# A change to a kernel

A Trainium2 kernel in raw Bass. Each change is traced through the code before it is run; then its result is given, and at the end why.

## The inputs

From the reference program:

~~~python
D_MODEL = 1024
BATCH = 1
SEQ = 512
DEPTH = 1
DEC_BATCH = 8
DEC_SEQ = 4
PAST_LEN = 4096
PAGE_SIZE = 128
W_MIX = 512
N_BRANCH = 4
RG_BLOCKS = 8
RG_BLOCK = W_MIX // RG_BLOCKS
RG_CONV = 4
RG_C = 8.0
CONF_CONV = 31
POOL_WINDOWS = (2, 4, 8, 16)
POOL_GROUPS = len(POOL_WINDOWS)
POOL_GW = W_MIX // POOL_GROUPS
POOL_BUF = max(POOL_WINDOWS) - 1
SC_CONV = 3
D_FF = -(-8 * D_MODEL // (3 * 256)) * 256
IN_COLS = 8 * W_MIX + N_BRANCH * D_MODEL
ALPHA = (2 * DEPTH) ** 0.25
BETA = (8 * DEPTH) ** -0.25
LN_EPS = 1e-5
kernel_name = "hybrid_rglru_conformer_pool_shortconv_decode_step"
~~~

The reference program's inputs, by name, type and shape:

~~~text
x_prompt: float32 [1, 512, 1024]
x_sample: float32 [8, 4, 1024]
state_rglru_h: float32 [1, 8, 512]
state_rglru_conv: float32 [1, 8, 3, 512]
state_conformer_conv: float32 [1, 8, 30, 512]
state_pool: float32 [1, 8, 15, 512]
state_shortconv: float32 [1, 8, 2, 512]
w_in: float32 [1, 1024, 8192]
rg_conv_w: float32 [1, 4, 512]
rg_conv_b: float32 [1, 512]
rg_w_a: float32 [1, 8, 64, 64]
rg_b_a: float32 [1, 512]
rg_w_x: float32 [1, 8, 64, 64]
rg_b_x: float32 [1, 512]
rg_lambda: float32 [1, 512]
cf_conv_w: float32 [1, 31, 512]
cf_conv_b: float32 [1, 512]
cf_ln_g: float32 [1, 512]
cf_ln_b: float32 [1, 512]
pool_w: float32 [1, 4, 128, 128]
pool_scale: float32 [1, 512]
sc_conv_w: float32 [1, 3, 512]
w_branch: float32 [1, 4, 512, 1024]
w_out: float32 [1, 1024, 1024]
ln1_g: float32 [1, 1024]
ln1_b: float32 [1, 1024]
w_ff_gate: float32 [1, 1024, 2816]
w_ff_up: float32 [1, 1024, 2816]
w_ff_down: float32 [1, 2816, 1024]
ln2_g: float32 [1, 1024]
ln2_b: float32 [1, 1024]
~~~

## The kernel

This version passes the check below. Parts that the changes do not touch are left out, as marked.

~~~python
from contextlib import ExitStack
import concourse.bass as bass
from concourse import mybir
F32 = mybir.dt.float32
F32R = mybir.dt.float32r
ALU = mybir.AluOpType
ACT = mybir.ActivationFunctionType
ds = bass.ds
P = 128
D = 1024
W = 512
SEQ = 512
B, T = 8, 4
NT = SEQ + B * T
HALF = NT // 2
FF = 2816
KD, KW, KF = D // P, W // P, FF // P
RING = 4
# ... lines 19 to 64 left out
def build(nc, i_, o_):
    with ExitStack() as ctx:
        def sem(name):
            return ctx.enter_context(nc.semaphore(name))
        CH = NT * 4
# ... lines 70 to 88 left out
        raw = [new(f"raw{s}", [P, 8, P], F32) for s in range(RING)]
# ... lines 90 to 107 left out
        merged = at("merged", [P, KD, NT], F32, at_f)
        S = [at(f"scr{j}", [P, NT], F32, at_s + j * CH) for j in range(4)]
# ... lines 110 to 142 left out
        hid = at("hid", [P, KF, NT], F32, at_r + KF * CH)
# ... lines 144 to 158 left out
        KH = KD // 2
        SB = 4 * KH * HALF * 4
        x_sum = at("x_sum", [P, 4, KH, HALF], F32, at_r + SB)
        x_sum_lo = at("x_sum_lo", [P, 4, KH, HALF], F32R, at_r + SB)
        x_sum_hi = at("x_sum_hi", [P, 4, KH, HALF], F32R, at_r)
        WB = KH * P * 4
# ... lines 165 to 167 left out
        w_sum = [[at(f"w_sum{p}{j}", [P, KH, P], F32, at_w[p][j]) for j in range(3)] for p in range(2)]
        w_sum_lo = [[at(f"w_sum_lo{p}{j}", [P, KH, P], F32R, at_w[p][j]) for j in range(3)] for p in range(2)]
        w_sum_hi = [[at(f"w_sum_hi{p}{j}", [P, KH, P], F32R, at_w[p][3 + j]) for j in range(3)]
                    for p in range(2)]
        up_1, up_2, gate_1, gate_2, kept_1, kept_2, kept_5 = (
            at(n, [P, HALF], F32, at_s + j * HALF * 4) for j, n in enumerate(
                ("up_1", "up_2", "gate_1", "gate_2", "kept_1", "kept_2", "kept_5")))
        def nth(q, d, per=1):
            return q * per + d if isinstance(q, int) else q[0] * (2 * per) + (q[1] * per + d)
        def has(q, back):
            return not isinstance(q, int) or q >= back
        def landed(q):
            half = q // 2 if isinstance(q, int) else q[0] + q[1] // 2
            return half * 16 + 16 * (LANDED_Q + 1)
        def hidden(q):
            return q + 2 if isinstance(q, int) else q[0] * 2 + (q[1] + 2)
# ... lines 184 to 210 left out
        main = ctx.enter_context(nc.psum_tensor("main", [P, 4, 512], F32))
# ... lines 212 to 215 left out
        def slot(s):
            return main[:, 2 * s:2 * s + 2, 0:HALF]
# ... lines 218 to 225 left out
        def pr(buf, w, first, n=SEQ):
            return buf[:, first:first + n]
        def sa(buf, w, first, n=T, b0=0, b1=B):
            return steps(buf[:, w + SEQ:w + SEQ + B * (w + T)])[:, b0:b1, first:first + n]
# ... lines 230 to 240 left out
        raw_landed = [sem(f"raw_landed{s}") for s in range(RING)]
# ... lines 242 to 265 left out
        norm_ready, affine_ready, x1_hi_ready, x1_lo_ready = map(
            sem, ("norm_ready", "affine_ready", "x1_hi_ready", "x1_lo_ready"))
        hid_hi_ready, hid_lo_ready = map(sem, ("hid_hi_ready", "hid_lo_ready"))
        x_sum_ready, x_sum_hi_ready, x_sum_lo_ready = map(
            sem, ("x_sum_ready", "x_sum_hi_ready", "x_sum_lo_ready"))
        t1_ready, t2_ready, t3_ready, t4_ready = map(sem, ("t1_ready", "t2_ready", "t3_ready", "t4_ready"))
        t_hi_ready, t_lo_ready = sem("t_hi_ready"), sem("t_lo_ready")
        left_hi_ready, left_lo_ready = sem("left_hi_ready"), sem("left_lo_ready")
        right_hi_ready, right_lo_ready = sem("right_hi_ready"), sem("right_lo_ready")
        p1_done, p2_done, p3_done, p4_done, p5_done, p6_done, p7_done = (
# ... lines 276 to 302 left out
        def _(sp):
            nc.disable_value_cache = True
            def unit(u, s, src):
                if not (isinstance(u, int) and u < RING):
                    sp.wait_ge(w_lo_ready, u - (RING - 1))
                sp.dma_start(raw[s][:, 0:src.shape[1], :], src).then_inc(raw_landed[s], 16)
# ... lines 309 to 372 left out
            for q in range(2):
                sp.wait_ge(w_lo_ready, U_FF + 2 * q + 2)
                for j, w in enumerate((w_g, w_u)):
                    sp.dma_start(raw[2 * q + j][:, :, :], w[:, :, (q + 2) * P:(q + 3) * P])\
                      .then_inc(raw_landed[2 * q + j], 16)
            with sp.Fori(1, QUADS // 2) as i:
                for p in range(2):
                    sp.wait_ge(right_lo_ready, i * 2 + (p - 1))
                    for j, w in enumerate((w_g, w_u)):
                        sp.dma_start(raw[2 * p + j][:, :, :], w[:, :, ds(i * (2 * P) + (p + 2) * P, P)])\
                          .then_inc(raw_landed[2 * p + j], 16)
            for m in range(KD):
                k = 0
                for part, n in enumerate(DOWN_SPLIT):
# ... lines 387 to 389 left out
                    if j == 2 * RING:
                        sp.wait_ge(stored, 2 * 16)
                        sp.wait_ge(p4_done, QUADS)
# ... lines 393 to 408 left out
        def _(pool):
# ... lines 410 to 426 left out
            def lo(u, s, n):
                pool.wait_ge(w_hi_ready, u + 1)
                pool.tensor_tensor(w_lo[s][:, 0:n, :], raw[s][:, 0:n, :], w_hi[s][:, 0:n, :].bitcast(F32),
                                   ALU.subtract).then_inc(w_lo_ready, 1)
# ... lines 431 to 449 left out
            def window_mean(c):
# ... lines 451 to 457 left out
                link(pool.tensor_tensor(m[:, 0:SEQ], m[:, 0:SEQ], cin_pad[:, PAD_C:PAD_C + SEQ], ALU.subtract))
                pool.tensor_tensor(steps(m[:, SEQ:NT]), steps(m[:, SEQ:NT]), sa(cin_pad, PAD_C, PAD_C),
                                   ALU.subtract).then_inc(cin_used, 1)
                pool.wait_ge(cin_used, c + 2)
                after(link(pool.tensor_copy(Y_C[:, c, :], m[:, 0:NT])))
                pool.tensor_tensor(Y_C[:, c + KW, :], m[:, 0:NT], Y_C[:, c, :].bitcast(F32), ALU.subtract)\
                    .then_inc(yc_made, 1)
                pool.wait_ge(yc_made, c + 1)
            for c in range(KW):
                for j in range(8):
                    u = RING + 8 * c + j
                    lo(u, u % RING, 8 if u < U_MIX else (8, KW)[u % 2])
                    if c == 0 and j == 2:
                        pool.wait_ge(sm_hi_ready, 1)
                        pool.tensor_tensor(sm_lo[:, :, :], sm_raw[:, :, :], sm_hi[:, :, :].bitcast(F32),
                                           ALU.subtract).then_inc(sm_lo_ready, 1)
# ... lines 474 to 495 left out
            def lo_to(u, dst, src_hi, s):
                pool.wait_ge(w_hi_ready, u + 1)
                pool.tensor_tensor(dst[:, :, :], raw[s][:, :, :], src_hi[:, :, :].bitcast(F32),
                                   ALU.subtract).then_inc(w_lo_ready, 1)
            def x1_lo(h, k):
                cols = slice(h * HALF, (h + 1) * HALF)
                pool.wait_ge(x1_hi_ready, h * KD + k + 1)
                pool.tensor_tensor(x_lo[:, k, cols], merged[:, k, cols], x_hi[:, k, cols].bitcast(F32),
                                   ALU.subtract).then_inc(x1_lo_ready, 1)
# ... lines 505 to 527 left out
        def _(act):
            def hi(u, s):
# ... lines 530 to 532 left out
                act.wait_ge(raw_landed[s], count)
                act.activation(w_hi[s][:, :, :], raw[s][:, :, :], ACT.Copy).then_inc(w_hi_ready, 1)
            def u_quot(u, s):
                return (u - s) * (16 // RING) + 16
            def in_tile(idx, c, ahead=True):
# ... lines 538 to 542 left out
                if kind == B_VAL:
                    act.wait_ge(glu_made, c + 1)
                    act.activation(halves(b_val[:, :]), ps, ACT.Copy).then_inc(out_sem, 1)
                elif kind == B_GATE:
                    act.activation(halves(b_sig[:, :]), ps, ACT.Sigmoid).then_inc(out_sem, 1)
                elif kind == D_C:
                    act.activation(halves(d_c[:, :]), ps, ACT.Copy).then_inc(out_sem, 1)
                elif kind == D_B:
                    act.wait_ge(db_used, c + 1)
                    act.activation(halves(d_b[:, :]), ps, ACT.Copy).then_inc(out_sem, 1)
                elif kind in (C_IN, A_X):
# ... lines 554 to 558 left out
                    act.activation(buf[:, w:w + HALF], a, ACT.Copy)
                    act.activation(buf[:, w + HALF:w + SEQ], b[:, 0:SEQ - HALF], ACT.Copy)
                    act.activation(sa(buf, w, w), steps(b[:, SEQ - HALF:HALF]), ACT.Copy)\
                       .then_inc(out_sem, 1)
                elif kind == A_GATE:
                    act.activation(halves(agate[:, c, :]), ps, ACT.Copy).then_inc(out_sem, 1)
# ... lines 565 to 567 left out
            act.activation(x_hi[:, :, SEQ:NT], aux[:, 3, 0:256].rearrange("p (k n) -> p k n", k=KD),
                           ACT.Copy).then_inc(x_hi_ready, 1)
            hi(0, 0)
            for k in range(KD):
                act.wait_ge(turned, k + 2)
                bank = (main, aux)[k // 4]
                act.activation(x_hi[:, k, 0:SEQ], bank[:, k % 4, :], ACT.Copy).then_inc(x_hi_ready, 1)
# ... lines 575 to 579 left out
            for g in range(2):
                act.wait_ge(turned, KD + 3 + g)
                act.activation(confT[:, 2 * g:2 * g + 2, :],
                               aux[:, 1 + g, 0:480].rearrange("p (c n) -> p c n", c=2), ACT.Copy)\
                   .then_inc(conf_ready if g == 0 else tile_out[1], 1)
            act.wait_ge(turned, KD + 5)
            act.activation(poolT[:, :, :], aux[:, 3, 0:480].rearrange("p (c n) -> p c n", c=KW), ACT.Copy)\
# ... lines 587 to 590 left out
            act.activation(sm_hi[:, :, :], sm_raw[:, :, :], ACT.Copy).then_inc(sm_hi_ready, 1)
            def pack_tails(c):
                act.wait_ge(cin_used, c + 2)
                act.wait_ge(ax_used, c + 2)
                for (buf, w, n0, n1) in ((glu_pad, PAD_B, 0, 240), (cin_pad, PAD_C, 240, 360),
                                         (ax_pad, PAD_A, 360, 384), (dch_pad, PAD_D, 384, 400)):
                    ins = act.activation(steps(packed[:, n0:n1]), sa(buf, w, T, w), ACT.Copy)
                ins.then_inc(rows_packed, 1)
            def store_tails(c):
                act.wait_ge(tails_taken, c + 2)
                act.wait_ge(tails_stored, c * (9 * 16) + 1)
                act.activation(st_s[:, :], aux[0:120, 0, 0:3 * P], ACT.Copy)
                act.activation(st_p[:, :], aux[0:30, 1, 0:4 * P], ACT.Copy)
                act.activation(st_short[:, :], aux[0:40, 0, 3 * P:4 * P], ACT.Copy).then_inc(tails_out, 1)
# ... lines 605 to 630 left out
            def side(j):
                if j < KW:
                    act.wait_ge(side_done, j + 1)
                    act.activation(halves(pool_t[:, j, :]), aslot(j % 2), ACT.Copy,
                                   scale=miscT[:, j, V_PSC:V_PSC + 1]).then_inc(side_out, 1)
                    act.wait_ge(side_out, j + 1)
                    act.activation(Y_C[:, j, :], pool_t[:, j, :], ACT.Copy).then_inc(yc_ready, 1)
# ... lines 638 to 685 left out
            for q in range(1, 4):
                with act.Fori(1 if q == 1 else 0, KD // 2) as i:
                    pairs(q, i)
                if q == 2:
                    act.wait_ge(h_turned, 1)
                    act.activation(h_rows[:, :], aux[0:1 + B, 0, :], ACT.Copy).then_inc(h_copied, 1)
            def square(h, m):
                act.wait_ge(r_ready, h * KD + m + 1)
                part = merged[:, m, h * HALF:(h + 1) * HALF]
                if m == 0:
# ... lines 696 to 698 left out
                    act.activation(sum_r, part, ACT.Copy)
                    act.activation(sum_q, part, ACT.Square).then_inc(rsq_ready, 1)
                    return
                if m == 1 and h == 1:
                    act.wait_ge(stat_done, 1)
                elif h * (KD - 2) + m - 2 > 0:
                    act.wait_ge(sq_summed, h * (KD - 2) + m - 2)
                act.activation(rsq[m % 2][:, :], part, ACT.Square).then_inc(rsq_ready, 1)
            def std(h):
                act.wait_ge(var_ready, h + 1)
                act.activation(norm_row[h][1], norm_row[h][1], ACT.Sqrt).then_inc(std_ready, 1)
            def affine(h, chunks):
                def part(buf, k):
                    return buf[:, k, h * HALF:(h + 1) * HALF]
                def x1_hi(k):
                    act.wait_ge(affine_ready, h * KD + k + 1)
                    act.activation(part(x_hi, k), part(merged, k), ACT.Copy).then_inc(x1_hi_ready, 1)
                for k in chunks:
                    act.wait_ge(norm_ready, h * KD + k + 1)
                    act.activation(part(merged, k), part(merged, k), ACT.Identity, scale=lnT[:, k:k + 1],
                                   bias=lnT[:, 8 + k:9 + k]).then_inc(affine_ready, 1)
                    if k > chunks[0]:
                        x1_hi(k - 1)
                x1_hi(chunks[-1])
            for m in range(KD):
                if m < RING:
                    act.wait_ge(raw_landed[m], ((U_OUT + RING) // RING) * 16 + 16)
                    act.activation(wx_hi[m][:, :, :], raw[m][:, :, :], ACT.Copy).then_inc(w_hi_ready, 1)
                square(0, m)
            for m in range(KD):
                if m < RING:
                    act.wait_ge(unit_done, U_OUT + m + 1)
                    hi(U_FF + m, m)
                square(1, m)
                if m == 0:
# ... lines 734 to 744 stand in the diff
                    act.wait_ge(p2_done, nth(q, -1))
                else:
                    act.wait_ge(unit_done, U_FF + 2 * q + 1)
                act.activation(w_hi[2 * p][:, :, :], raw[2 * p][:, :, :], ACT.Copy).then_inc(left_hi_ready, 1)
            def right_high(q, p):
                act.wait_ge(t3_ready, nth(q, 1))
                if has(q, 2):
                    act.wait_ge(p7_done, nth(q, -1))
                else:
# ... lines 754 to 762 stand in the diff
                    act.wait_ge(c11_ready, nth(q, 0))
                act.activation(kept_1[:, :], main[:, p, 0:HALF], ACT.Copy).then_inc(kept_1_ready, 1)
            def keep_5(q, p):
                act.wait_ge(p5_done, nth(q, 1))
                if has(q, 1):
                    act.wait_ge(c22_ready, nth(q, 0))
                act.activation(kept_5[:, :], main[:, 2 + p, 0:HALF], ACT.Copy).then_inc(kept_5_ready, 1)
            def keep_2(q, p):
                act.wait_ge(p6_done, nth(q, 1))
                if has(q, 1):
                    act.wait_ge(c12_ready, nth(q, 0))
                act.activation(kept_2[:, :], main[:, p, 0:HALF], ACT.Copy).then_inc(kept_2_ready, 1)
            def silu_1(q):
                act.wait_ge(c11_ready, nth(q, 1))
                act.activation(gate_1[:, :], gate_1[:, :], ACT.Silu).then_inc(gate_1_ready, 1)
            def silu_2(q, p):
                act.wait_ge(p4_done, nth(q, 1))
                if has(q, 1):
                    act.wait_ge(hid_2_ready, nth(q, 0))
                act.activation(gate_2[:, :], main[:, p, 0:HALF], ACT.Silu).then_inc(gate_2_ready, 1)
            def hid_high(k):
                if k == KD:
                    act.wait_ge(p7_done, QUADS)
                if k >= 2:
                    act.wait_ge(hid_2_ready, k - 1)
                    act.wait_ge(hid_1_ready, k - 1)
                else:
                    act.wait_ge(tile_out[1], T_FF + k + 2)
                act.activation(h_hi(k), hid[:, k, :], ACT.Copy).then_inc(hid_hi_ready, 1)
            def quad(q, p, before, after):
                left_high(after, 1 - p)
                keep_1(q, p)
                sum_high(after, 1 - p, 0)
                keep_5(q, p)
                right_high(after, 1 - p)
                if has(q, 1):
                    silu_2(before, 1 - p)
                sum_high(after, 1 - p, 1)
# ... lines 801 to 817 stand in the diff
                quad(q, q % 2, q - 1, q + 1)
            with act.Fori(1, QUADS // 2 - 1) as i:
                for p in (1, 0):
                    o = 2 - p
                    quad((i, o), p, (i, o - 1), (i, o + 1))
            last = QUADS - 1
            for j in range(2):
                act.wait_ge((p2_done, p7_done)[j], last)
                hi(U_DOWN + j, j)
                if j == 0:
                    keep_1(last, 1)
                    hid_high(0)
            keep_5(last, 1)
            hid_high(1)
            silu_2(last - 1, 0)
            hid_high(2)
            hid_high(3)
            keep_2(last, 1)
            hid_high(4)
            hid_high(5)
            hid_high(6)
            silu_1(last)
            hid_high(7)
            for j in range(2, RING):
                act.wait_ge((p2_done, p7_done)[j - 2], QUADS)
                hi(U_DOWN + j, j)
                for k in range(KD + 5 * (j - 2), KD + 5 * (j - 1)):
                    hid_high(k)
            silu_2(last, 1)
            for k in range(KD + 10, KF):
                hid_high(k)
            def rows(m):
                act.wait_ge(rows_turned, m + 1)
                act.activation(r_tok[:, :, m * P:m * P + P],
                               aux[:, m % 2, :].rearrange("p (j n) -> p j n", j=NTILE), ACT.Copy)
                act.activation(rs_tok[:, m * P:m * P + P], aux[0:B * T, 2 + m % 2, 0:P], ACT.Copy)\
# ... lines 854 to 862 left out
            act.activation(r_tok[:, 0:2, D - P:D], aux[:, 1, 0:2 * P].rearrange("p (j n) -> p j n", j=2),
                           ACT.Copy).then_inc(rows_out, 1)
            for h, (j0, j1, j, cols) in enumerate(((0, 2, 1, slice(0, D)), (2, 5, 3, slice(D // 2, D)))):
                if h == 1:
                    act.wait_ge(rows_turned, KD + 1)
                    act.activation(r_tok[:, 2:4, D - P:D],
                                   aux[:, 1, 2 * P:4 * P].rearrange("p (j n) -> p j n", j=2), ACT.Copy)
                    act.activation(rs_tok[:, D - P:D], aux[0:B * T, 3, 0:P], ACT.Copy).then_inc(rows_out, 1)
# ... lines 871 to 878 left out
        def _(pe):
# ... lines 880 to 887 left out
            def unit(u, s, xs, ps_slot, first=True, last=True, n0=0, ready=None):
                pe.wait_ge(w_lo_ready, u + 1)
                n = len(xs)
                for k, (xh, xl) in enumerate(xs):
                    if ready:
                        pe.wait_ge(ready, n0 + k + 1)
                    for j, (w, x) in enumerate(((w_lo, xh), (w_hi, xl), (w_hi, xh))):
                        for h in range(2):
                            ps = slot(ps_slot) if isinstance(ps_slot, int) else ps_slot
                            mm = pe.matmul(ps[:, h, :], w[s][:, k, :],
                                           x[:, h * HALF:(h + 1) * HALF],
                                           start=(first and k == 0 and j == 0),
# ... lines 900 to 907 left out
            for j in range(SEQ // P):
                pe.wait_ge(x_landed[j], 16)
                for k in range(KD):
                    if j == 0 and k == KD - 1:
                        pe.wait_ge(x_lo_ready, 1)
                    bank = (main, aux)[k // 4]
# ... lines 914 to 1019 left out
            def half_unit(hi_w, lo_w, xs, bank, h, ready=None, n0=0, first=True, last=True, k0=0):
                cols = slice(h * HALF, (h + 1) * HALF)
                for k, (xh, xl) in enumerate(xs, k0):
                    if ready:
                        pe.wait_ge(ready, n0 + k + 1)
                    for j, (w, x) in enumerate(((lo_w, xh), (hi_w, xl), (hi_w, xh))):
                        mm = pe.matmul(bank, w[:, k, :], x[:, cols], start=(first and k == k0 and j == 0),
                                       stop=(last and k == k0 + len(xs) - 1 and j == 2))
                return mm
            def sums(h):
# ... lines 1030 to 1035 left out
                pe.matmul(b0, ones[:, :], merged[:, KD - 1, h * HALF:(h + 1) * HALF], start=False, stop=True)
# ... lines 1037 to 1042 left out
            for h in range(2):
                for m in range(KD):
# ... lines 1045 to 1050 left out
                    if step < RING:
                        half_unit(*w, xs[:KD - 1], main[:, step, 0:HALF], 0,
                                  ready=merged_ready if step == 0 else None, last=False)
                        if step == RING - 1:
                            pe.wait_ge(merged_ready, KD)
                            for j in range(RING):
                                half_unit(w_hi[j], w_lo[j], xs[KD - 1:], main[:, j, 0:HALF], 0,
                                          first=False, k0=KD - 1).then_inc(half_done, 1)
                        continue
                    half_unit(*w, xs, main[:, step % 4, 0:HALF], h)\
# ... lines 1061 to 1063 left out
            def ff_bank(j, h):
                return main[:, 2 * j + h, 0:HALF] if j < 2 else aux[:, 2 * h + j - 2, 0:HALF]
            for j in range(4):
                pe.wait_ge(w_lo_ready, U_FF + j + 1)
                if j < 2:
                    pe.wait_ge(r_ready, 2 * KD - 3 + 2 * j)
                else:
                    pe.wait_ge(norm_ready, KD)
                if j == 0:
                    half_unit(w_hi[j], w_lo[j], x_in[:KH], ff_bank(j, 0), 0, ready=x1_lo_ready, last=False)
                    sums(1)
                    half_unit(w_hi[j], w_lo[j], x_in[KH:], ff_bank(j, 0), 0, ready=x1_lo_ready,
                              first=False, k0=KH)
                else:
                    half_unit(w_hi[j], w_lo[j], x_in, ff_bank(j, 0), 0)
            pe.wait_ge(r_ready, 2 * KD)
            for k in range(KD):
                pe.wait_ge(x1_lo_ready, KD + k + 1)
                for j in range(2):
                    mm = half_unit(w_hi[j], w_lo[j], x_in[k:k + 1], ff_bank(j, 1), 1, first=(k == 0),
                                   last=(k == KD - 1), k0=k)
                    if k == KD - 1:
                        mm.then_inc(unit_done, 1)
            pe.wait_ge(norm_ready, 2 * KD)
            for j in range(2, 4):
                half_unit(w_hi[j], w_lo[j], x_in, ff_bank(j, 1), 1).then_inc(unit_done, 1)
            def block_x(k0, h):
                cols = slice(h * HALF, (h + 1) * HALF)
                return [(x_hi[:, k0 + k, cols], x_lo[:, k0 + k, cols]) for k in range(KH)]
            def sum_x(j):
                return [(x_sum_hi[:, j, k, :], x_sum_lo[:, j, k, :]) for k in range(KH)]
            def multiply(bank, hi_w, lo_w, k0, xs, first=False):
                for k, (xh, xl) in enumerate(xs):
                    for j, (w, x) in enumerate(((lo_w, xh), (hi_w, xl), (hi_w, xh))):
                        mm = pe.matmul(bank, w[:, k0 + k, :], x, start=(first and k == 0 and j == 0),
                                       stop=(k == KH - 1 and j == 2), skip_group_check=not first)
                return mm
# ... lines 1101 to 1107 stand in the diff
                sums_ = [(w_sum_hi[p][j], w_sum_lo[p][j]) for j in range(3)]
                pe.wait_ge(left_lo_ready, nth(q, 1))
                if has(q, 2):
# ... lines 1111 to 1117 stand in the diff
                else:
                    pe.wait_ge(tile_out[1], T_FF + 2)
                    pe.wait_ge(x_sum_lo_ready, 1)
                multiply(bank_c, *sums_[0], 0, sum_x(0), first=True).then_inc(p5_done, 1)
                if has(q, 1):
                    last_product(before, 1 - p)
                pe.wait_ge(t_lo_ready, nth(q, 2, 3))
                pe.wait_ge(kept_1_ready, nth(q, 1))
                if not has(q, 2):
                    pe.wait_ge(x_sum_lo_ready, 2)
                multiply(bank_a, *sums_[1], 0, sum_x(1)).then_inc(p6_done, 1)
                if has(q, 2):
# ... lines 1130 to 1136 stand in the diff
                    pe.wait_ge(x_sum_lo_ready, 4)
                multiply(bank_c, *right, KH, sum_x(2)).then_inc(p3_done, 1)
                pe.wait_ge(kept_2_ready, nth(q, 1))
                multiply(bank_a, *right, 0, sum_x(3)).then_inc(p7_done, 1)
            for q in range(3):
                quad(q, q % 2, q - 1)
            with pe.Fori(1, QUADS // 2 - 1) as i:
                for p in (1, 0):
                    quad((i, 2 - p), p, (i, 1 - p))
            quad(QUADS - 1, 1, QUADS - 2)
            def turn_rows(m):
                pe.wait_ge(r_ready, 2 * KD + m + 1)
                if m >= 2:
                    pe.wait_ge(rows_out, m - 1)
                r = S[m % 2]
                for j in range(NTILE):
                    pe.transpose(aux[:, m % 2, j * P:j * P + P], r[:, j * P:j * P + P], ident[:, :])
                pe.transpose(aux[0:B * T, 2 + m % 2, 0:P], r[:, SEQ:NT], ident[:, :]).then_inc(rows_turned, 1)
            pe.wait_ge(tile_out[1], T_DOWN + 1)
            for m in range(KD - 1):
                if m == 1:
                    pe.wait_ge(c12_ready, QUADS)
                elif m == 2:
                    pe.wait_ge(gate_2_ready, QUADS)
                if m >= 2:
                    pe.wait_ge(tile_out[m % 2], T_DOWN + m // 2 + 1)
                k = 0
                for part, n in enumerate(DOWN_SPLIT):
                    u = U_DOWN + 3 * m + part
                    unit(u, u % RING, [(h_hi(k + j), h_lo[:, k + j, :]) for j in range(n)],
                         down_slot(m), first=(part == 0), last=(part == 2), n0=k,
                         ready=hid_lo_ready if m == 0 else None)
                    if m == 0 and part == 0:
                        last_product(QUADS - 1, 1)
                    k += n
# ... lines 1172 to 1174 left out
            for h in range(2):
                k = 0
                for part, n in enumerate(DOWN_SPLIT):
# ... lines 1178 to 1180 left out
                    mm = half_unit(w_hi[u % RING], w_lo[u % RING],
                                   [(h_hi(k + j), h_lo[:, k + j, :]) for j in range(n)],
                                   main[:, 2 + h, 0:HALF], h, first=(part == 0), last=(part == 2))
# ... lines 1184 to 1204 left out
        def _(ve):
# ... lines 1206 to 1210 left out
            ve.tensor_tensor(x_lo[:, :, SEQ:NT], aux[:, 3, 0:256].rearrange("p (k n) -> p k n", k=KD),
                             x_hi[:, :, SEQ:NT].bitcast(F32), ALU.subtract).then_inc(x_lo_ready, 1)
            for k in range(KD):
                ve.wait_ge(x_hi_ready, k + 2)
                bank = (main, aux)[k // 4]
                ve.tensor_tensor(x_lo[:, k, 0:SEQ], bank[:, k % 4, :], x_hi[:, k, 0:SEQ].bitcast(F32),
                                 ALU.subtract).then_inc(x_lo_ready, 1)
# ... lines 1218 to 1261 left out
            def split(src, hi_ap, lo_ap):
                after(link(ve.tensor_copy(hi_ap, src)))
                return ve.tensor_tensor(lo_ap, src, hi_ap.bitcast(F32), ALU.subtract)
            def every(buf, w, taps):
                first = buf[:, w + SEQ:w + SEQ + B * (w + T)]
                return bass.AP(first.tensor, first.offset, [first.ap[0], [w + T, B], [1, T], [1, taps]])
            def per_tap(c, first, taps):
                v = miscT[:, c, first:first + taps]
# ... lines 1270 to 1293 left out
            for c in range(KW):
# ... lines 1295 to 1304 left out
                first = CONF_TAPS_0 if c == 0 else CONF_TAPS_1
                conformer_taps(c, range(0, first), taps_done)
# ... lines 1307 to 1319 left out
                conformer_taps(c, range(first, CONF_TAPS_2), taps_done)
# ... lines 1321 to 1337 left out
                ve.tensor_tensor(Y_A[:, c + KW, :], xc[:, c, :], Y_A[:, c, :].bitcast(F32), ALU.subtract)\
# ... lines 1339 to 1347 left out
            def product(q, i, mm):
# ... lines 1349 to 1352 left out
                if q == 0:
                    ve.tensor_tensor(halves(merged[:, m, :]), slot(1), halves(sig[mm][:, :]), ALU.mult)\
# ... lines 1355 to 1359 left out
                v = link(ve.tensor_tensor(merged[:, m, :], merged[:, m, :], prod[:, :], ALU.add))
                after(v)
                if q == 3:
                    split(merged[:, m, :], Y_C[:, m, :], Y_A[:, m, :]).then_inc(merged_ready, 1)
# ... lines 1364 to 1372 left out
            def recurrence(c):
# ... lines 1374 to 1385 left out
                ve.tensor_tensor(Y_A[:, c + KW, :], s_b[:, :], Y_A[:, c, :].bitcast(F32), ALU.subtract)\
                    .then_inc(ya_ready, 1)
                ve.wait_ge(ya_ready, c + 1)
            def statistics(n, mean, var, prod2, sem_out):
# ... lines 1390 to 1392 left out
                after(link(ve.scalar_tensor_tensor(halves(var[:, :]), aslot(1), 1.0 / n, halves(prod2[:, :]),
                                                   ALU.mult, ALU.subtract)))
# ... lines 1395 to 1397 left out
            for i in range(KD // 2):
# ... lines 1399 to 1402 left out
                if i == 1:
                    for c in range(KW):
                        ve.wait_ge(yc_ready, c + 1)
                        ve.tensor_tensor(Y_C[:, c + KW, :], pool_t[:, c, :], Y_C[:, c, :].bitcast(F32),
                                         ALU.subtract).then_inc(yc_split, 1)
            for q in range(1, 4):
# ... lines 1409 to 1415 left out
                with ve.Fori(0, KD // 2) as i:
                    ch.enter(i, (0, 2 + PER_REC, 2 + PER_B, 4)[q])
                    if q == 2:
                        t = bconv[:, i, :]
                        after(link(ve.tensor_tensor(t, t, b_mean[:, :], ALU.subtract)))
# ... lines 1421 to 1444 left out
            def residual_half(h, m):
                step, cols = h * KD + m, slice(h * HALF, (h + 1) * HALF)
                bank = main[:, step % 4, 0:HALF]
# ... lines 1448 to 1451 left out
                ve.scalar_tensor_tensor(merged[:, m, cols], x_hi[:, m, cols].bitcast(F32), ALPHA, bank,
                                        ALU.mult, ALU.add).then_inc(r_ready, 1)
                ve.wait_ge(r_ready, step + 1)
                if 1 <= m < KD - 1:
                    if m == 1:
                        ve.wait_ge(rsq_ready, h * KD + 1)
                    if m == KD - 2:
                        if h == 1:
                            ve.wait_ge(stat_done, 1)
                        ve.tensor_tensor(acc_r[:, :], sum_r, merged[:, m, cols], ALU.add).then_inc(acc_ready, 1)
                    else:
                        after(link(ve.tensor_tensor(sum_r, sum_r, merged[:, m, cols], ALU.add)))
            def add_square(h, m):
                ve.wait_ge(rsq_ready, h * KD + m + 1)
                out = acc_q[:, :] if m == KD - 2 else sum_q
                ve.tensor_tensor(out, sum_q, rsq[m % 2][:, :], ALU.add).then_inc(sq_summed, 1)
                ve.wait_ge(sq_summed, h * (KD - 2) + m)
            def half_statistics(h):
                ve.wait_ge(stat_done, h + 1)
                b0, b1 = norm_row[h]
                after(link(ve.tensor_scalar(mean_h[:, :], b0, 1.0 / D, None, ALU.mult)))
                after(link(ve.scalar_tensor_tensor(tmp_h[:, :], b0, 1.0 / D, mean_h[:, :], ALU.mult, ALU.mult)))
                after(link(ve.scalar_tensor_tensor(b1, b1, 1.0 / D, tmp_h[:, :], ALU.mult, ALU.subtract)))
                ve.tensor_scalar(b1, b1, 0.0, EPS, ALU.max, ALU.add).then_inc(var_ready, 1)
                after(link(ve.tensor_scalar(b0, b0, 1.0 / D, None, ALU.mult)))
            def inverse(h):
                ve.wait_ge(std_ready, h + 1)
                after(link(ve.reciprocal(norm_row[h][1], norm_row[h][1])))
            def normalise(h, chunks):
                def part(k):
                    return merged[:, k, h * HALF:(h + 1) * HALF]
                centred = link(ve.tensor_tensor(part(chunks[0]), part(chunks[0]), norm_row[h][0], ALU.subtract))
                for k in chunks:
                    now = centred
                    if k != chunks[-1]:
# ... lines 1487 to 1492 stand in the diff
                    add_square(0, m - 1)
            for m in range(KD):
                residual_half(1, m)
                if m >= 2:
                    add_square(1, m - 1)
                if m == 0:
                    half_statistics(0)
                elif m <= 4:
# ... lines 1501 to 1507 stand in the diff
            ch.flush()
            def ff_product(f, up_slot):
                ve.wait_ge(tile_out[0], T_FF + f + 2)
# ... lines 1511 to 1538 stand in the diff
                                 ALU.subtract).then_inc(left_lo_ready, 1)
            def right_low(q, p):
                s_ = 2 * p + 1
# ... lines 1542 to 1551 stand in the diff
                if has(q, 1):
                    ve.wait_ge(hid_1_ready, nth(q, 0))
                ve.tensor_tensor(gate_1[:, :], aux[:, p, 0:HALF], kept_1[:, :], ALU.add).then_inc(c11_ready, 1)
            def add_12(q, p):
                ve.wait_ge(p3_done, nth(q, 1))
                ve.wait_ge(kept_2_ready, nth(q, 1))
                ve.tensor_tensor(up_1[:, :], main[:, 2 + p, 0:HALF], kept_2[:, :], ALU.add).then_inc(c12_ready, 1)
            def add_22(q, p):
                ve.wait_ge(p7_done, nth(q, 1))
                ve.wait_ge(kept_5_ready, nth(q, 1))
                if has(q, 1):
                    ve.wait_ge(hid_2_ready, nth(q, 0))
                ve.tensor_tensor(up_2[:, :], main[:, p, 0:HALF], kept_5[:, :], ALU.add).then_inc(c22_ready, 1)
# ... lines 1565 to 1582 stand in the diff
                    hidden_2(before)
                last_sum(after_, 1 - p)
                sum_low(after_, 1 - p, 1)
                right_low(after_, 1 - p)
# ... lines 1587 to 1619 stand in the diff
            with ve.Fori(1, QUADS // 2 - 1) as i:
                for p in (1, 0):
                    o = 2 - p
                    quad((i, o), p, (i, o - 1), (i, o + 1))
            def hid_low(k):
                ve.wait_ge(hid_hi_ready, k + 1)
                ve.tensor_tensor(h_lo[:, k, :], hid[:, k, :], h_hi(k).bitcast(F32), ALU.subtract)\
                  .then_inc(hid_lo_ready, 1)
            last = QUADS - 1
            add_22(last - 1, 0)
            hidden_1(last - 1)
            hid_low(0)
            hid_low(1)
            hidden_2(last - 1)
            for k in range(2, 6):
                hid_low(k)
            add_11(last, 1)
            hid_low(6)
            add_12(last, 1)
            hid_low(7)
            add_22(last, 1)
            hidden_1(last)
            for k in range(KD, KD + 10):
                hid_low(k)
            hidden_2(last)
            for k in range(KD + 10, KF):
                hid_low(k)
            def row_statistics(m):
                ve.wait_ge(rows_out, m + 1)
                for j in range(NTILE):
                    link(ve.bn_stats(bn[:, j, m, :], r_tok[:, j, m * P:m * P + P]))
                link(ve.bn_stats(bn[0:B * T, NTILE, m, :], rs_tok[:, m * P:m * P + P]))
            for m in range(KD - 1):
                if m >= 2:
                    ve.wait_ge(rows_turned, m - 1)
# ... lines 1655 to 1657 left out
            def residual_last(h):
                cols = slice(h * HALF, (h + 1) * HALF)
                ve.scalar_tensor_tensor(S[2][:, cols], x_lo[:, KD - 1, cols].bitcast(F32), ALPHA,
                                        main[:, 2 + h, 0:HALF], ALU.mult, ALU.add).then_inc(last_out, 1)
# ... lines 1662 to 1682 left out
            def finish(t, q, j, cols):
                after(link(ve.scalar_tensor_tensor(t, t, bn_mv[0:q, j, 0:1], g_row[0:q, cols],
                                                   ALU.subtract, ALU.mult)))
# ... lines 1686 to 1728 left out
~~~

## The check

Each version is built for the chip and then run in the instruction-level simulator with its race detector on. The run must end, and the outputs must be finite and agree with the reference within bounds. A version can fail by a data race, a semaphore race, a deadlock, NaN or inf, wrong values, a read of memory that it has not written, or a refusal by the build. The simulator fills memory that was never written with NaN and refuses most reads of bytes that still belong to an earlier tile. The race detector takes semaphore waits and drains, with what follows from them, as order. Queue order serves between TensorE's matmuls and transposes, except in the row-tile case below; on another engine it does not order a compute instruction's write after an earlier compute instruction's read, whatever the distance. It also counts as data races, when nothing orders them, two engines on one PSUM bank and 32-partition quadrant, reads included; two matmuls from different row tiles of one tiling mode into one bank and quadrant; and two Pool instructions in which different Q7 cores both read or both write the same 16 partitions, the cores being counted from each operand's start partition. A wait on an engine's compute instruction covers its earlier compute instructions. Most reads of SBUF or PSUM bytes last written under another tensor's name are refused, padding included.

## Change 1, to the kernel above

~~~diff
--- before.py
+++ after.py
@@ -734,11 +734,16 @@
                     std(0)
                 elif m <= 4:
                     affine(0, (2 * m - 2, 2 * m - 1))
-            std(1)
-            affine(1, range(KD))
             def x_sum_high(j):
                 act.wait_ge(x_sum_ready, j + 1)
                 act.activation(x_sum_hi[:, j, :, :], x_sum[:, j, :, :], ACT.Copy).then_inc(x_sum_hi_ready, 1)
+            def sum_high(q, p, j):
+                act.wait_ge((t1_ready, t2_ready, t4_ready)[j], nth(q, 1))
+                act.activation(w_sum_hi[p][j][:, :, :], w_sum[p][j][:, :, :], ACT.Copy).then_inc(t_hi_ready, 1)
+            x_sum_high(0)
+            sum_high(0, 0, 0)
+            std(1)
+            affine(1, range(KD))
             def left_high(q, p):
                 act.wait_ge(raw_landed[2 * p], landed(q))
                 if has(q, 2):
@@ -754,9 +759,6 @@
                     act.wait_ge(unit_done, U_FF + 2 * q + 2)
                 act.activation(w_hi[2 * p + 1][:, :, :], raw[2 * p + 1][:, :, :], ACT.Copy)\
                    .then_inc(right_hi_ready, 1)
-            def sum_high(q, p, j):
-                act.wait_ge((t1_ready, t2_ready, t4_ready)[j], nth(q, 1))
-                act.activation(w_sum_hi[p][j][:, :, :], w_sum[p][j][:, :, :], ACT.Copy).then_inc(t_hi_ready, 1)
             def keep_1(q, p):
                 act.wait_ge(p1_done, nth(q, 1))
                 if has(q, 1):
@@ -801,17 +803,15 @@
                 keep_2(q, p)
                 sum_high(after, 1 - p, 2)
                 silu_1(q)
-            x_sum_high(0)
-            sum_high(0, 0, 0)
+            sum_high(0, 0, 1)
+            sum_high(0, 0, 2)
+            x_sum_high(1)
+            x_sum_high(2)
             act.wait_ge(unit_done, U_FF + 1)
             act.activation(halves(S[0][:, :]), slot(0), ACT.Silu).then_inc(tile_out[0], 1)
             left_high(0, 0)
-            x_sum_high(1)
-            sum_high(0, 0, 1)
-            x_sum_high(2)
+            x_sum_high(3)
             right_high(0, 0)
-            sum_high(0, 0, 2)
-            x_sum_high(3)
             act.wait_ge(unit_done, U_FF + 3)
             act.activation(halves(S[1][:, :]), gate_f1, ACT.Silu).then_inc(tile_out[0], 1)
             for q in range(3):
@@ -1101,7 +1101,7 @@
             def last_product(q, p):
                 pe.wait_ge(t_lo_ready, nth(q, 3, 3))
                 pe.wait_ge(c22_ready, nth(q, 1))
-                multiply(main[:, p, 0:HALF], w_sum_hi[p][2], w_sum_lo[p][2], 0, block_x(KH, 1))                    .then_inc(p4_done, 1)
+                multiply(main[:, p, 0:HALF], w_sum_hi[p][2], w_sum_lo[p][2], 0, block_x(KH, 0)).then_inc(p4_done, 1)
             def quad(q, p, before):
                 bank_a, bank_b, bank_c = main[:, p, 0:HALF], aux[:, p, 0:HALF], main[:, 2 + p, 0:HALF]
                 left, right = (w_hi[2 * p], w_lo[2 * p]), (w_hi[2 * p + 1], w_lo[2 * p + 1])
@@ -1111,7 +1111,7 @@
                     pe.wait_ge(gate_2_ready, nth(q, -1))
                 else:
                     pe.wait_ge(tile_out[0], T_FF + 2)
-                multiply(bank_a, *left, 0, block_x(0, 0), first=True).then_inc(p1_done, 1)
+                multiply(bank_a, *left, 0, block_x(0, 1), first=True).then_inc(p1_done, 1)
                 pe.wait_ge(t_lo_ready, nth(q, 1, 3))
                 if has(q, 2):
                     pe.wait_ge(c12_ready, nth(q, -1))
@@ -1130,7 +1130,7 @@
                     pe.wait_ge(c11_ready, nth(q, -1))
                 else:
                     pe.wait_ge(tile_out[q], T_FF + 3)
-                multiply(bank_b, *left, KH, block_x(KH, 0), first=True).then_inc(p2_done, 1)
+                multiply(bank_b, *left, KH, block_x(KH, 1), first=True).then_inc(p2_done, 1)
                 pe.wait_ge(right_lo_ready, nth(q, 1))
                 pe.wait_ge(kept_5_ready, nth(q, 1))
                 if not has(q, 2):
@@ -1487,6 +1487,37 @@
                         centred = link(ve.tensor_tensor(part(k + 1), part(k + 1), norm_row[h][0], ALU.subtract))
                     after(now)
                     ve.tensor_tensor(part(k), part(k), norm_row[h][1], ALU.mult).then_inc(norm_ready, 1)
+            def halves_of(p):
+                return (raw[2 * p][:, 0:KH, :], raw[2 * p + 1][:, 0:KH, :],
+                        raw[2 * p][:, KH:KD, :], raw[2 * p + 1][:, KH:KD, :])
+            def two_sums(q, p):
+                b11, b12, b21, b22 = halves_of(p)
+                ve.wait_ge(raw_landed[2 * p], landed(q))
+                ve.wait_ge(raw_landed[2 * p + 1], landed(q))
+                if has(q, 2):
+                    ve.wait_ge(p5_done, nth(q, -1))
+                ve.tensor_tensor(w_sum[p][0][:, :, :], b12, b11, ALU.subtract).then_inc(t1_ready, 1)
+                ve.tensor_tensor(b12, b22, b12, ALU.subtract).then_inc(t3_ready, 1)
+            def third_sum(q, p):
+                ve.wait_ge(t1_ready, nth(q, 1))
+                if has(q, 2):
+                    ve.wait_ge(p6_done, nth(q, -1))
+                ve.tensor_tensor(w_sum[p][1][:, :, :], halves_of(p)[3], w_sum[p][0][:, :, :], ALU.subtract)\
+                  .then_inc(t2_ready, 1)
+            def last_sum(q, p):
+                ve.wait_ge(t2_ready, nth(q, 1))
+                if has(q, 2):
+                    ve.wait_ge(p4_done, nth(q, -1))
+                ve.tensor_tensor(w_sum[p][2][:, :, :], halves_of(p)[2], w_sum[p][1][:, :, :], ALU.subtract)\
+                  .then_inc(t4_ready, 1)
+            def sum_low(q, p, j):
+                ve.wait_ge(t_hi_ready, nth(q, j + 1, 3))
+                ve.tensor_tensor(w_sum_lo[p][j][:, :, :], w_sum[p][j][:, :, :],
+                                 w_sum_hi[p][j][:, :, :].bitcast(F32), ALU.subtract).then_inc(t_lo_ready, 1)
+            def sum_x(j, a, b, op):
+                ve.tensor_tensor(x_sum[:, j, :, :], a, b, op).then_inc(x_sum_ready, 1)
+            a11, a12 = merged[:, 0:KH, HALF:NT], merged[:, KH:KD, HALF:NT]
+            a21, a22 = merged[:, 0:KH, 0:HALF], merged[:, KH:KD, 0:HALF]
             for m in range(KD):
                 residual_half(0, m)
                 if m >= 2:
@@ -1501,7 +1532,12 @@
                     if m == 1:
                         inverse(0)
                     normalise(0, (2 * m - 2, 2 * m - 1))
+            ve.wait_ge(affine_ready, KD)
+            sum_x(0, a21, a22, ALU.add)
+            two_sums(0, 0)
             half_statistics(1)
+            third_sum(0, 0)
+            sum_low(0, 0, 0)
             inverse(1)
             normalise(1, range(KD))
             ve.wait_ge(norm_ready, 2 * KD)
@@ -1511,28 +1547,6 @@
                 ve.wait_ge(unit_done, U_FF + 2 * f + 2)
                 ve.tensor_tensor(halves(hid[:, f, :]), up_slot, halves(S[f][:, :]), ALU.mult)\
                   .then_inc(tile_out[1], 1)
-            def halves_of(p):
-                return (raw[2 * p][:, 0:KH, :], raw[2 * p + 1][:, 0:KH, :],
-                        raw[2 * p][:, KH:KD, :], raw[2 * p + 1][:, KH:KD, :])
-            def first_sums(q, p):
-                b11, b12, b21, b22 = halves_of(p)
-                ve.wait_ge(raw_landed[2 * p], landed(q))
-                ve.wait_ge(raw_landed[2 * p + 1], landed(q))
-                if has(q, 2):
-                    ve.wait_ge(p5_done, nth(q, -1))
-                ve.tensor_tensor(w_sum[p][0][:, :, :], b12, b11, ALU.subtract).then_inc(t1_ready, 1)
-                ve.tensor_tensor(b12, b22, b12, ALU.subtract).then_inc(t3_ready, 1)
-                ve.wait_ge(t1_ready, nth(q, 1))
-                if has(q, 2):
-                    ve.wait_ge(p6_done, nth(q, -1))
-                ve.tensor_tensor(w_sum[p][1][:, :, :], b22, w_sum[p][0][:, :, :], ALU.subtract)\
-                  .then_inc(t2_ready, 1)
-            def last_sum(q, p):
-                ve.wait_ge(t2_ready, nth(q, 1))
-                if has(q, 2):
-                    ve.wait_ge(p4_done, nth(q, -1))
-                ve.tensor_tensor(w_sum[p][2][:, :, :], halves_of(p)[2], w_sum[p][1][:, :, :], ALU.subtract)\
-                  .then_inc(t4_ready, 1)
             def left_low(q, p):
                 ve.wait_ge(left_hi_ready, nth(q, 1))
                 ve.tensor_tensor(w_lo[2 * p][:, :, :], raw[2 * p][:, :, :], w_hi[2 * p][:, :, :].bitcast(F32),
@@ -1542,10 +1556,6 @@
                 ve.wait_ge(right_hi_ready, nth(q, 1))
                 ve.tensor_tensor(w_lo[s_][:, :, :], raw[s_][:, :, :], w_hi[s_][:, :, :].bitcast(F32),
                                  ALU.subtract).then_inc(right_lo_ready, 1)
-            def sum_low(q, p, j):
-                ve.wait_ge(t_hi_ready, nth(q, j + 1, 3))
-                ve.tensor_tensor(w_sum_lo[p][j][:, :, :], w_sum[p][j][:, :, :],
-                                 w_sum_hi[p][j][:, :, :].bitcast(F32), ALU.subtract).then_inc(t_lo_ready, 1)
             def add_11(q, p):
                 ve.wait_ge(p2_done, nth(q, 1))
                 ve.wait_ge(kept_1_ready, nth(q, 1))
@@ -1565,18 +1575,19 @@
             def hidden_1(q):
                 ve.wait_ge(gate_1_ready, nth(q, 1))
                 ve.wait_ge(c12_ready, nth(q, 1))
-                ve.tensor_tensor(hid[:, hidden(q), 0:HALF], gate_1[:, :], up_1[:, :], ALU.mult)\
+                ve.tensor_tensor(hid[:, hidden(q), HALF:NT], gate_1[:, :], up_1[:, :], ALU.mult)\
                   .then_inc(hid_1_ready, 1)
             def hidden_2(q):
                 ve.wait_ge(gate_2_ready, nth(q, 1))
                 ve.wait_ge(c22_ready, nth(q, 1))
-                ve.tensor_tensor(hid[:, hidden(q), HALF:NT], gate_2[:, :], up_2[:, :], ALU.mult)\
+                ve.tensor_tensor(hid[:, hidden(q), 0:HALF], gate_2[:, :], up_2[:, :], ALU.mult)\
                   .then_inc(hid_2_ready, 1)
             def quad(q, p, before, after_):
                 if has(q, 1):
                     add_22(before, 1 - p)
                     hidden_1(before)
-                first_sums(after_, 1 - p)
+                two_sums(after_, 1 - p)
+                third_sum(after_, 1 - p)
                 left_low(after_, 1 - p)
                 sum_low(after_, 1 - p, 0)
                 if has(q, 1):
@@ -1587,33 +1598,27 @@
                 add_11(q, p)
                 sum_low(after_, 1 - p, 2)
                 add_12(q, p)
-            def sum_x(j, a, b, op):
-                ve.tensor_tensor(x_sum[:, j, :, :], a, b, op).then_inc(x_sum_ready, 1)
             def sum_x_low(j):
                 ve.wait_ge(x_sum_hi_ready, j + 1)
                 ve.tensor_tensor(x_sum_lo[:, j, :, :], x_sum[:, j, :, :], x_sum_hi[:, j, :, :].bitcast(F32),
                                  ALU.subtract).then_inc(x_sum_lo_ready, 1)
-            a11, a12 = merged[:, 0:KH, 0:HALF], merged[:, KH:KD, 0:HALF]
-            a21, a22 = merged[:, 0:KH, HALF:NT], merged[:, KH:KD, HALF:NT]
-            first_sums(0, 0)
             last_sum(0, 0)
-            ve.wait_ge(affine_ready, 2 * KD)
-            sum_x(0, a21, a22, ALU.add)
-            sum_low(0, 0, 0)
+            ve.wait_ge(affine_ready, KD + KH)
             ve.wait_ge(x_sum_ready, 1)
             sum_x(1, x_sum[:, 0, :, :], a11, ALU.subtract)
             sum_x_low(0)
+            sum_low(0, 0, 1)
+            ve.wait_ge(affine_ready, 2 * KD)
+            ve.wait_ge(x_sum_ready, 2)
+            sum_x(2, a12, x_sum[:, 1, :, :], ALU.subtract)
+            sum_x(3, a11, a21, ALU.subtract)
+            sum_low(0, 0, 2)
+            sum_x_low(1)
             ff_product(0, slot(1))
             left_low(0, 0)
-            ve.wait_ge(x_sum_ready, 2)
-            sum_x(2, a12, x_sum[:, 1, :, :], ALU.subtract)
-            sum_x_low(1)
-            sum_low(0, 0, 1)
-            sum_x(3, a11, a21, ALU.subtract)
             sum_x_low(2)
+            sum_x_low(3)
             right_low(0, 0)
-            sum_low(0, 0, 2)
-            sum_x_low(3)
             ff_product(1, up_f1)
             for q in range(3):
                 quad(q, q % 2, q - 1, q + 1)
~~~

### Trace

1. Hunks in diff order.
   - act: `x_sum_high` and `sum_high` are defined earlier. `x_sum_high(0)` and `sum_high(0, 0, 0)` are issued before `std(1)`.
   - act prologue: `sum_high` 1 and 2 and `x_sum_high` 1 and 2 come before the wait on `U_FF + 1`. `x_sum_high(3)` sits between `left_high` and `right_high`.
   - pe: `last_product` takes `block_x(KH, 0)`, p1 takes `block_x(0, 1)`, p2 takes `block_x(KH, 1)`.
   - ve: `first_sums` is split into `two_sums` and `third_sum`, and a11/a12 and a21/a22 trade column halves.
   - ve: after the half-1 residual loop come a wait on `affine_ready` KD, `sum_x(0)` and `two_sums(0, 0)`. `third_sum` and `sum_low(0,0,0)` stand between `half_statistics(1)` and `inverse(1)`.
   - ve: `hidden_1` writes `HALF:NT` and `hidden_2` writes `0:HALF`.
   - ve prologue: reordered, with a new wait on `KD + KH`.

2. Are the values still right? With A1 = columns HALF:NT and A2 = columns 0:HALF, the sums are s0 = a21+a22, s1 = s0-a11, s2 = a12-s1 and s3 = a11-a21. P1 is a11·b11 and uses `block_x(0, 1)`. P2 is a12·b21 and uses `block_x(KH, 1)`. The product with t4 takes a22, now `block_x(KH, 0)`. C11 = P1+P2 goes through `gate_1` and C12 through `up_1`, both row block 1, so `hidden_1` must write `HALF:NT`, and it does. C21 and C22 feed `gate_2` and `up_2`, written to `0:HALF`. Every use of a half moved together. `ff_product` covers both halves and is not affected.

3. Weight sums: t1 = b12-b11, t3 = b22-b12 in place, t2 = b22-t1, t4 = b21-t2. `halves_of(p)[3]` is raw[2p+1][KH:KD], which is b22. The t3 instruction writes only b12, so b22 is intact when `third_sum` reads it later. `halves_of(p)[2]` is b21. Values hold.

4. Is `merged` ready for the early `sum_x(0)`? It reads columns 0:HALF, all KD chunks. act issues `affine(0, ...)` at m = 1 to 4, giving `affine_ready` 8 = KD, which ve waits for. `sum_x(1)` reads a11, chunks 0 to 3 of half 1. `affine(1, range(KD))` increments in k order, so 12 = `KD + KH` covers them. `sum_x(2)` reads chunks 4 to 7 and follows the wait for 16. `sum_x(3)` comes after it too. The reads of `x_sum[:, 0]` and `x_sum[:, 1]` follow waits for `x_sum_ready` 1 and 2. No in-place `sum_x_low` destroys an input first: `sum_x_low(0)` follows `sum_x(1)`, whose completion must be checked.

5. `x_sum_lo` shares its address with `x_sum`. `sum_x(1)` reads `x_sum[:, 0]` and `sum_x_low(0)` then rewrites it, waiting only on `x_sum_hi_ready` 1. The old text had those two calls adjacent with the same wait, so that pair is unaltered. `sum_x_low(1)` follows `sum_x(2)` with `sum_x(3)` and `sum_low(0,0,2)` between; formerly it followed directly. No printed wait on `x_sum_ready` 3 stands before it on ve, but act's order gives no help: `x_sum_high(1)` needs only 2. The relation is that of the old code.

6. The same form for weights: `third_sum(0,0)` reads `w_sum[0][0]`, and `sum_low(0,0,0)` writes `w_sum_lo[0][0]` at the same `at_w` address, after `t_hi_ready` 1. act raises that after `t1_ready` 1 only, with no link to t2. Formerly `last_sum(0, 0)`, with its `t2_ready` wait, stood before `sum_low(0,0,0)`. Is this a new race? The steady quad already issues the t2 sum, `left_low` and `sum_low(..., 0)` with no t2 wait. The retained pair in `two_sums` writes b12 directly after an instruction that reads it. Both are instances of a Vector write after an earlier Vector read over identical patterns in a version stated to pass. The stated rule says queue order does not serve here, so this stays an open doubt, weakened by those instances.

7. Does the handshake close before `std(1)`? ve finishes `add_square(1, 6)`, which needs act's `square(1, 6)`, already in the loop. It then raises `x_sum_ready` 1, so act's `x_sum_high(0)` runs. `two_sums` waits for raw_landed[0] and [1], whose DMAs wait for `w_lo_ready` U_FF+2. act's `hi(U_FF+m)` ran inside the loop. Pool's order for those lows is left out, but PE itself needs U_FF+1 ahead of `sums(1)`. `t1_ready` 1 releases `sum_high`. `half_statistics(1)` raises `var_ready` 2 before ve blocks on `t_hi_ready` 1. `std(1)` then raises `std_ready` 2 and `inverse(1)` goes on. No cycle appears.

8. Prologue by hand. act: t_hi 2 needs t2 (given in `third_sum`), and t_hi 3 needs t4. ve gives t4 in `last_sum` straight after `norm_ready` 16. `x_sum_high(1)` needs x_sum 2, given after `affine_ready` 12. ve's `sum_low(0,0,1)` needs t_hi 2, issued ahead on act. `x_sum_high(2)` needs 3, raised before ve waits t_hi 3 and x_sum_hi 2. ve `ff_product(0)` needs act's Silu after unit U_FF+1, whose PE inputs come from `affine(1)` and Pool. `left_low` needs `left_high`, and `sum_x_low(2)` needs hi 3. `sum_x_low(3)` needs hi 4, raised before `right_high`. `right_low` follows. All close.

9. Counts: each semaphore (t_hi, t_lo, x_sum_hi, x_sum_lo) is still raised once per call, in index order 0, 1, 2 (and 3). PE's waits of 1, 2 and 4 on `x_sum_lo_ready` and `nth(q, j, 3)` on `t_lo_ready` keep their meaning. No count has a second incrementing engine.

10. PE operands: `block_x(0, 1)` and `block_x(KH, 1)` need x_hi/x_lo of half 1. PE already waited for `x1_lo_ready` KD+k+1 up to 16 in the FF units. Half 0 was consumed earlier with its own waits. Shapes stay [P, 272].

11. `two_sums` changes raw[1] in place early. Could the old contents still be read by U_FF+1's Pool subtract? The load waits for `w_lo_ready` U_FF+2, and ve waits for the load. Later, `right_high` waits for `t3_ready` 1, and `left_high` reads raw[0] only.

12. Aliasing of the early writes. `x_sum` is 4·4·272·4 = 17408 bytes from at_r + 17408, and `hid` starts at at_r + 47872, so those two are apart. ve has passed every half-1 residual, so the output projection's PE reads are finished. What is no longer behind ve is `sums(1)`: its reads of `acc_r`, `acc_q` and rsq precede `stat_done` 2, which ve waits for only afterwards. The places of these buffers and of `at_w` are left out, so overlap cannot be shown.

13. PSUM: the moved sums use SBUF only. The Silu and keep reads retain their waits, and no bank gains a new pair.

14. Weighing: the half swap is consistent, the handshakes close, and all new `merged` reads are covered. The riskiest new access is ve's early `x_sum`/`w_sum` writing ahead of `stat_done` 2. For the inputs of `sum_x(0)` the closing line is `ve.wait_ge(affine_ready, KD)`; for the `w_sum` writes the addresses are unprinted. The second doubt is the write after read of step 6. Neither is certain, and a data race would be the first failure if one exists. The forecast is a pass.

Verdict before the run: it passes the check (chance of passing: 70 in 100).

### Result

The version passed the check. It also gave the right result on a Trainium2 chip.

## Why change 1 passed

A near version failed with a data race:

~~~text
RaceCondition: Single-core race (core 0)
READ(x_sum_126) without proper synchronization with prior op WRITE(x_sum_lo_127) which is DVE instruction #549, but this READ is only synchronized with DVE instructions through #547.
Prior Instruction I-8100 : DVE TensorTensor wait:S[x_sum_hi_ready]>=1 out=[dt.float32r@x_sum_lo_127_set:[[4352, 128], [1, 1088]]] in=[dt.float32@x_sum_126_set:[[4352, 128], [1, 1088]], dt.float32@x_sum_hi_128_set:[[4352, 128], [1, 1088]]] op=AluOpType.subtract  update:S[x_sum_lo_ready]++1
[cut]
~~~

From that version to this one:

~~~diff
--- before.py
+++ after.py
@@ -1604,9 +1604,10 @@
                                  ALU.subtract).then_inc(x_sum_lo_ready, 1)
             last_sum(0, 0)
-            sum_x_low(0)
-            ve.wait_ge(affine_ready, 2 * KD)
+            ve.wait_ge(affine_ready, KD + KH)
             ve.wait_ge(x_sum_ready, 1)
             sum_x(1, x_sum[:, 0, :, :], a11, ALU.subtract)
+            sum_x_low(0)
             sum_low(0, 0, 1)
+            ve.wait_ge(affine_ready, 2 * KD)
             ve.wait_ge(x_sum_ready, 2)
             sum_x(2, a12, x_sum[:, 1, :, :], ALU.subtract)
~~~

The tightest place is the reuse of `x_sum[:, 0]`. `x_sum_lo` is declared at the same address, `at_r + SB`, so `sum_x_low(0)` replaces the fp32 sum by its low part in place. `sum_x(1)` needs the full sum: it computes `x_sum[:, 0, :, :]` minus `a11`. Here `sum_x(1, x_sum[:, 0, :, :], a11, ALU.subtract)` stands before `sum_x_low(0)`, so it reads the sum first. Its other operand, chunks 0 to 3 of half 1, is covered by `ve.wait_ge(affine_ready, KD + KH)`, which is 12.

The near version put `sum_x_low(0)` first. The message names the write as I-8100, DVE #549, a subtract waiting for `x_sum_hi_ready` 1 and raising `x_sum_lo_ready`: that is `sum_x_low(0)`. The unsynchronised read of `x_sum` is likely `sum_x(1)`, whose `x_sum_ready` 1 wait names only `sum_x(0)`. By the code it would also have taken the low part in place of the sum; its values were not run to an end.

The rule is the check's, and the Vector engine page agrees that queue order is not enough: on the Vector engine a read after the engine's own write needs a wait or an explicit drain. The remaining order, `sum_x_low(0)` writing after `sum_x(1)` reads, has no printed wait. The kernel before had the same adjacent pair; both versions pass, and nothing printed says why that is accepted.

The trace in hindsight. The forecast was right. Steps 4 and 5 decided it: they set `sum_x(1)` before the in-place `sum_x_low(0)`. The recount agrees: KD + KH is 12, `x_sum` takes 17408 bytes, `hid` starts at `at_r` + 47872. Step 14 ranked early writes ahead of `stat_done` 2 as the riskiest access; the near run points to the order of step 5 instead. Step 12 rested on left-out addresses and on the left-out body of `sums`, step 7 partly on Pool's left-out order. The pass settles for the checker the doubts of steps 6 and 12, and step 7's handshake; it does not explain why the write after read in step 6 is accepted.

To carry over. When Vector instructions are reordered around a low-part subtract that overwrites its fp32 source under another name, check that every reader of the full value is issued before it. A wait on the semaphore of the original sum does not order a read after the later overwrite.
